# Two-layer transformer trunk: attention, convolution, MLPs and gates with split float32r products

A Trainium2 kernel in Tile, and a series of changes to it. Each change is traced through the code, then its result is given.

The kernel keeps activations transposed, as eight blocks of 128 features by 768 tokens, and runs attention, MLP, gate and convolution stages over them. Most float32 operands are split into a float32r high part, copied by the Scalar engine, and a low part, subtracted by the Vector engine, and the Tensor engine sums three partial products in PSUM. MLP and convolution chunks use a seven-product block scheme (`Weights7`, `Sums`, `Acts`), while the first `PLAIN` chunks multiply directly. Buffers are shared through tags: `S` slots, the six rotating `q` tags of `big`, weight tags such as `whi` and `zhi`, and the PSUM banks A, B and C. Tile derives the waits from reads and writes, and `manual_schedule` blocks keep the written order on the engines they name, with postponed steps held in `pend` and run by `late`.

## The inputs

The reference program's inputs, by name, type and shape:

~~~text
x_prompt: float32 [1, 512, 1024]
x_sample: float32 [1, 256, 1024]
p_prompt: float32 [2, 1, 512, 256]
p_sample: float32 [2, 1, 256, 256]
rel_bias: float32 [32, 16]
attn_w_qkv: float32 [1, 1024, 1536]
attn_w_o: float32 [1, 1024, 1024]
attn_sink: float32 [1, 16]
conv_w_in: float32 [1, 1024, 3072]
conv_w: float32 [1, 3, 1024]
conv_w_out: float32 [1, 1024, 1024]
mlp_w_up: float32 [2, 1024, 4096]
mlp_w_down: float32 [2, 4096, 1024]
ple_w_gate: float32 [2, 1024, 1024]
ple_w_proj: float32 [2, 256, 1024]
norm_mix: float32 [2, 1024]
norm_mlp: float32 [2, 1024]
norm_ple: float32 [2, 1024]
final_norm: float32 [1024]
~~~

## The kernel

This version passes the check below. Parts that the changes do not touch are left out, as marked.

~~~python
import itertools
from contextlib import ExitStack
import numpy as np
import concourse.bass as bass
import concourse.tile as tile
from concourse import mybir
from concourse._compat import with_exitstack
from concourse.masks import make_identity
F32 = mybir.dt.float32
F32R = mybir.dt.float32r
AF = mybir.ActivationFunctionType
ALU = mybir.AluOpType
PSUM = bass.MemoryType.PSUM
DRAM = bass.MemoryType.DRAM
P = 128
D = 1024
KB = D // P
SEQS = (512, 256)
T = sum(SEQS)
HEADS, KV, HD = 16, 4, 64
REP = HEADS // KV
FF = 4096
EPS = 1e-6
NEG = -1e30
CH = 1024
BM, BS, BO, BT, BL = 1, 3, 1, 2, 5
NA = 1
FG = 4
NG = FF // (FG * P)
H = T // 2
SKEW = 511
ROWS = 32
EXP_LN = "natural_log_exp_and_others"
BACC = dict(dynamic_dma_scratch_size=512)
@with_exitstack
def trunk_kernel(ctx: ExitStack, tc: tile.TileContext, a: dict, out: bass.AP):
    nc = tc.nc
    act, dve, pe = nc.scalar, nc.vector, nc.tensor
    const = ctx.enter_context(tc.tile_pool(name="const", bufs=1))
    main = ctx.enter_context(tc.tile_pool(name="main", bufs=1))
    slots = ctx.enter_context(tc.tile_pool(name="slots", bufs=1))
    wp = ctx.enter_context(tc.tile_pool(name="wp", bufs=2))
    stat = ctx.enter_context(tc.tile_pool(name="stat", bufs=1))
    dram = ctx.enter_context(tc.tile_pool(name="dram", bufs=1, space=DRAM))
    act.preload_act_table_set(EXP_LN)
    tmp, turn, shift = None, 0, 0
    vec = const.tile([P, 7 * KB + 3 * KB], F32, name="vec")
    def gain(i, m):
        return vec[:, i * KB + m : i * KB + m + 1]
    def tap(t, m):
        return vec[:, (7 + t) * KB + m : (7 + t) * KB + m + 1]
    sink = const.tile([P, HEADS], F32, name="sink")
    ident = const.tile([P, P], F32, name="ident")
    make_identity(nc, ident[:])
    ones32 = const.tile([P, P], F32, name="ones32")
    dve.memset(ones32[:], 1.0)
    ones = const.tile([P, P], F32R, name="ones")
    dve.tensor_copy(ones[:], ones32[:])
    eps = const.tile([P, 1], F32, name="eps")
    dve.memset(eps[:], EPS)
    def split(hi, lo, src):
        first = act.activation(hi, src, AF.Copy)
        dve.tensor_tensor(lo, src, hi.bitcast(F32), ALU.subtract)
        return first.ins
    def fetch(src):
        raw = wp.tile([P, CH], F32, name="wraw", bufs=3)
        nc.sync.dma_start(raw[:, : src.shape[1]], src)
        return raw
    def weight(src, n, raw=None, tag="w"):
        m = CH if src is None else src.shape[1]
        if raw is None:
            raw = fetch(src)
        pool, bufs = (wp, 2) if tag == "w" else (more, 1)
        hi, lo = (pool.tile([P, CH], F32R, tag=f"{tag}{p}", name=f"{tag}{p}", bufs=bufs) for p in ("hi", "lo"))
        split(hi[:, :m], lo[:, :m], raw[:, :m])
        return blocks(hi[:, :m], n), blocks(lo[:, :m], n)
    BANKS = {"A": 4, "C": 2, "B": 2}
    def bank(tag, name):
        return psum.tile([P, 512], F32, tag=tag, name=name, bufs=BANKS[tag])
# ... lines 80 to 85 left out
    def both(name="mm", tag=None):
        return [t[:, :H] for t in fresh(name, 2, tag)]
    def pieces(ps):
        return [(t, H * i, H * i + H) for i, t in enumerate(ps)]
    def group2(ps, terms, first=True, last=True):
        n = len(terms)
        for i, (wh, wl, xh, xl) in enumerate(terms):
            for j, (w, x) in enumerate(((wh, xh), (wh, xl), (wl, xh))):
                for t, o, e in pieces(ps):
                    pe.matmul(t, lhsT=w, rhs=x[:, o:e], start=first and i == 0 and j == 0, stop=last and i == n - 1 and j == 2)
    def group(ps, terms, tokens=T):
        n = len(terms)
        for i, (wh, wl, xh, xl) in enumerate(terms):
# ... lines 99 to 109 left out
    def slot(i, name, dt=F32R, n=T):
        return (slots if i < 32 else more).tile([P, n], dt, tag=f"S{i}", name=name)
    def big(name, dt=F32):
        nonlocal turn
        if more is None:
            return tmp.tile([P, T], dt, tag="t", name=name)
        turn += 1
        return tmp.tile([P, T], dt, tag=f"q{turn % 6}", name=name, bufs=1)
    def terms_of(w, xs, col=0):
        hi, lo = w
        c = slice(col, col + P)
        return [(wh[:, c], wl[:, c], xh, xl) for wh, wl, xh, xl in zip(hi, lo, *xs)]
    def blocks(t, n):
        m = t.shape[1] // n
        return [t[:, i * m : (i + 1) * m] for i in range(n)]
    class Norm:
        n = T
        def __init__(self, i, name, places, acc, rstd=None):
            self.i, self.name, self.places, self.rplace = i, name, places, rstd
            self.xs = [], []
            self.acc = slot(acc, f"acc_{name}", F32)[:, : self.n]
# ... lines 131 to 144 left out
                dve.tensor_tensor(self.acc, self.acc, sq, ALU.add)
        def temp(self, name, dt=F32):
            if more is not None:
                return big(name, dt)[:, : self.n]
            return tmp.tile([P, T], dt, tag="n", name=name, bufs=3)[:, : self.n]
        aside = temp
        ready = False
        def acc_parts(self):
            ah, al = self.aside("ah", F32R), self.aside("al", F32R)
            self.last = split(ah, al, self.acc)
            return ah, al
        def table(self):
            if not self.ready:
                with tc.issue_after(self.last):
                    act.preload_act_table_set(EXP_LN)
            self.ready = True
        def sum_squares(self, psum, also=None, parts=None, tag=None):
            n = self.n
            ah, al = parts or self.acc_parts()
            terms = [(ones, ah), (ones, al)]
            if also is not None:
                sq = self.temp("sq")
                dve.tensor_tensor(sq, also, also, ALU.mult)
                terms.append((ones32, sq))
            if more is None:
                t = psum.tile([P, 1024], F32, tag="mm", name="ss")
# ... lines 171 to 176 left out
            return out
        def rstd(self, psum, ss=None):
            for step in self.rstd_steps(psum, ss):
                step()
            return self.r
        def rstd_steps(self, psum, ss=None):
            n = self.n
            if ss is None:
                ss = self.sum_squares(psum)
            v, ln, y = (self.aside(name) for name in ("v", "ln", "y"))
            def logs():
                self.table()
                for t, o, e in ss:
                    dve.tensor_scalar(v[:, o:e], t, 1.0 / D, EPS, ALU.mult, ALU.add)
                for t, o, e in ss:
                    act.activation(ln[:, o:e], t, AF.Ln, scale=1.0 / D, bias=eps[:])
                act.activation(y, ln, AF.Exp, scale=-0.5)
                act.activation(ln, y, AF.Square)
            def newton():
                dve.scalar_tensor_tensor(v, ln, -0.5, v, ALU.mult, ALU.mult)
            def result():
                if self.rplace is None:
                    self.r = stat.tile([P, n], F32, tag="rstd", name=f"rstd_{self.name}")[:]
                else:
                    self.r = slot(self.rplace, f"rstd_{self.name}", F32)[:, :n]
                dve.scalar_tensor_tensor(self.r, v, 1.5, y, ALU.add, ALU.mult)
            return [logs, newton, result]
    QS7 = {"w11": "x11", "s1": "t1", "s2": "t2", "w12": "x21", "s3": "t3", "s4": "x22", "w22": "t4"}
    class Norm7(Norm):
        def __init__(self, i, name, places, aside, acc, rstd=None, spare={}):
            super().__init__(i, name, places, acc, rstd)
            self.spare = spare
            self.free, self.x12 = list(places), list(aside)
            self.xs = {k: {} for k in (*QS7.values(), "x12")}
        def place(self):
            return slot(self.free.pop(0), "xs7")
        def aside(self, name, dt=F32):
            if name in self.spare:
                return slot(self.spare[name], name, dt)[:]
            return self.temp(name, dt)
# ... lines 217 to 231 left out
        def block(self, m, xb):
            self.plain_block(m, xb)
            self.square(m, xb)
        def combine(self, m):
            return self.copied(m, m + KB // 2).steps()
        def copied(self, *ms):
            self.q = getattr(self, "q", [])
            for m in ms:
                q = big("q")
                act.activation(q[:], x(m), AF.Copy, scale=gain(self.i, m))
                self.q.append(q)
            if len(self.q) == 2:
                (q1, q2), self.q = self.q, []
                return Sums(q1, q2, [self.free.pop(0) for _ in range(4)], self.xs, m % (KB // 2))
    class Sums:
        def __init__(self, q1, q2, places, xs, m):
            self.q1, self.q2, self.places, self.xs, self.m = q1, q2, places, xs, m
        def keep(self, t, names):
            for j, k in enumerate(names):
                self.xs[k][self.m] = tuple(p[:, j * H : j * H + H] for p in t)
        def t13(self):
            q1, q2 = self.q1, self.q2
            dve.tensor_tensor(q1[:, :H], q1[:, :H], q1[:, H:], ALU.subtract)
            dve.tensor_tensor(q1[:, H:], q2[:, H:], q1[:, H:], ALU.subtract)
        def t42(self):
            q1, q2 = self.q1, self.q2
            dve.scalar_tensor_tensor(q2[:, H:], q1[:, :H], -1.0, q2[:, H:], ALU.mult, ALU.subtract)
            dve.scalar_tensor_tensor(q2[:, :H], q2[:, H:], -1.0, q2[:, :H], ALU.mult, ALU.subtract)
        def high(self, i):
            t = [slot(self.places[2 * i + p], "t7") for p in range(2)]
            act.activation(t[0][:], (self.q1, self.q2)[i][:], AF.Copy)
            self.keep(t, (("t1", "t3"), ("t4", "t2"))[i])
            self.t = self.t + [t] if i else [t]
        def low(self, i):
            hi, lo = self.t[i]
            dve.tensor_tensor(lo[:], (self.q1, self.q2)[i][:], hi[:].bitcast(F32), ALU.subtract)
        def steps(self):
            return [
                self.t13,
                lambda: self.high(0),
                self.t42,
                lambda: self.high(1),
                lambda: self.low(0),
                lambda: self.low(1),
            ]
    class Acts(Sums):
        def highx(self, i):
            q = (self.q1, self.q2)[i]
            if i == 0:
                t = slot(self.places[4], "act")
                self.x1 = t[:, :H], t[:, H:]
                act.activation(t[:, :H], q[:, :H], AF.Copy)
                self.xs["x11"][self.m] = self.x1
            else:
                self.x2 = [slot(self.places[5 + p], "act") for p in range(2)]
                act.activation(self.x2[0][:], q[:], AF.Copy)
                self.keep(self.x2, ("x21", "x22"))
        def lowx(self, i):
            if i == 0:
                hi, lo = self.x1
                dve.tensor_tensor(lo, self.q1[:, :H], hi.bitcast(F32), ALU.subtract)
            else:
                hi, lo = self.x2
                dve.tensor_tensor(lo[:], self.q2[:], hi[:].bitcast(F32), ALU.subtract)
    class Weights7:
        def __init__(self, src1, src2, plain=False):
            self.plain = plain
            self.raw = [fetch(src1), fetch(src2)]
            self.w, self.parts, self.due = {}, {}, set()
            if not plain:
                self.s = [more.tile([P, CH], F32, tag=f"sum{i}", name="sum", bufs=1) for i in range(2)]
        def sums32(self):
            (r1, r2), a = self.raw, self.s[0]
            dve.tensor_tensor(a[:, :512], r1[:, :512], r2[:, :512], ALU.add)
            dve.tensor_tensor(a[:, 512:], a[:, :512], r2[:, 512:], ALU.add)
        def sums14(self):
            (r1, r2), (a, b) = self.raw, self.s
            dve.tensor_tensor(b[:, :512], r2[:, :512], r2[:, 512:], ALU.add)
            dve.tensor_tensor(b[:, 512:], r1[:, 512:], a[:, 512:], ALU.add)
        def high(self, group):
            self.due.add(group)
            names = self.GROUPS[group]
            if group in ("s32", "s14"):
                src = self.s[group == "s14"][:]
            else:
                src = self.raw[group != "direct"][:, CH - 512 * len(names) :]
            n = len(names) * 512
            if group == "s32" or (self.plain and group == "direct"):
                tag = "z"
            else:
                tag = "v" if group == "w22" else None
            if tag is None:
                hi, lo = (wp.tile([P, CH], F32R, name=f"w{p}", bufs=2) for p in ("hi", "lo"))
            else:
                hi, lo = (more.tile([P, n], F32R, tag=f"{tag}{p}", name=f"{tag}{p}", bufs=1) for p in ("hi", "lo"))
            act.activation(hi[:], src, AF.Copy)
            self.parts[group] = hi, lo, src
            for i, k in enumerate(names):
                c = slice(512 * i, 512 * i + 512)
                self.w[k] = hi[:, c], lo[:, c]
        def low(self, group):
            if group not in self.due:
                return
            self.due.remove(group)
            hi, lo, src = self.parts[group]
            dve.tensor_tensor(lo[:], src, hi[:].bitcast(F32), ALU.subtract)
        def split(self, group):
            self.high(group)
            self.low(group)
        GROUPS = {
            "direct": ("w11", "w12"),
            "second": ("w21", "w22"),
            "s32": ("s3", "s2"),
            "s14": ("s1", "s4"),
            "w22": ("w22",),
        }
    def product7(ps, w, key, xs, start, step=P, col=0):
        hi, lo = w.w[key]
        rhs = xs[QS7[key]]
        ks = [(slice(step * i + col, step * i + col + P), rhs[i]) for i in range(512 // step)]
        terms = [(hi[:, c], p) for c, ps_ in ks for p in ps_] + [(lo[:, c], ps_[0]) for c, ps_ in ks]
        for i, (a, b) in enumerate(terms):
            pe.matmul(ps, lhsT=a, rhs=b, start=start and i == 0, stop=i == len(terms) - 1, skip_group_check=True)
    pj = [dram.tile([KB, P, T], F32, name=f"pj{l}") for l in range(2)]
    def mixer_attention():
        s1, s2 = ExitStack(), ExitStack()
        psum = s2.enter_context(tc.tile_pool(name="psK", bufs=3, space=PSUM))
        nonlocal tmp
        ap = s1.enter_context(tc.tile_pool(name="attn", bufs=2))
        tmp = s1.enter_context(tc.tile_pool(name="tmpA", bufs=3))
        KHI, KLO, QS = (0, 1, 4, 8), (2, 3, 5, 9), (6, 7, 14, 15, 10, 11, 12, 13)
        khh, kll, qst = {}, {}, {}
        def pair(j, name, dt=F32):
            return main.tile([P, 2, T], dt, tag=f"x{j}", name=name)
        x = [pair(j, "x_in") for j in range(KB // 2)]
        def xin(m):
            return x[m // 2][:, m % 2, :]
        ET = mybir.EngineType
# ... lines 370 to 373 left out
        def products(terms):
            if not split_products:
                ps = psum.tile([P, 1024], F32, tag="mm", name="mm")
                group(ps, terms)
                yield ps[:, :T], 0, T
                return
            o = 0
            for i, n in enumerate(SEQS):
                ps = psum.tile([P, 512], F32, tag=f"mm{i}", name="mm", bufs=BM)
                group(ps, [(wh, wl, xh[:, o : o + n], xl[:, o : o + n]) for wh, wl, xh, xl in terms], n)
                yield ps[:, :n], o, o + n
                o += n
        def step(l, m, w, part, tag, vector):
            if tag == "L":
                t = ap.tile([P, T], F32, tag="L", name="pjs", bufs=BL)
            else:
                t = big("pjs")
            for ps, o, e in products(terms_of(w, part, col=m % 4 * P)):
                if vector:
                    dve.tensor_copy(t[:, o:e], ps)
                else:
                    act.activation(t[:, o:e], ps, AF.Copy)
            nc.sync.dma_start(pj[l][m], t[:])
        with tc.manual_schedule(engines=order):
            w0 = wp.tile([P, CH], F32, name="wraw", bufs=3)
# ... lines 399 to 410 left out
            rb = ap.tile([32, HEADS], F32, name="rb", bufs=1)
            nc.sync.dma_start(rb[:], a["rel_bias"][:])
            oh = ap.tile([32, 512], F32, tag="bias", name="oh", bufs=2)
            nc.sync.dma_start(oh[:], a["onehot"][:])
            mk = ap.tile([HEADS, 512], F32, tag="bias", name="mk", bufs=2)
            nc.sync.dma_start(mk[:], a["mask"][:].broadcast_to([HEADS, 512]))
            nc.sync.dma_start(sink[:], a["sink"][:].broadcast_to([P, HEADS]))
            hi = wp.tile([P, CH], F32R, name="whi", bufs=2)
            lo = wp.tile([P, CH], F32R, name="wlo", bufs=2)
# ... lines 420 to 435 left out
            bp = psum.tile([P, 512], F32, tag="S", name="bp", bufs=2)
            pe.matmul(bp[:HEADS, :], lhsT=rb[:], rhs=oh[:], start=True, stop=True)
            brow = tmp.tile([HEADS, 512], F32, tag="t", name="brow")
# ... lines 439 to 442 left out
        with s1:
            rawv = [fetch(a["w_v"][:, :T])]
            wq.append(fetch(a["w_q"][1]))
            skew = dram.tile([HEADS, (ROWS + 1) * SKEW], F32, name="skew")
# ... lines 447 to 452 left out
            def keys(c, kps):
                t = big("kt")
                for ps, o, e in kps:
                    dve.tensor_tensor(t[:, o:e], ps, r[:, o:e], ALU.mult)
                hi = big("kh", F32R)
                lo = big("kl", F32R)
                split(hi[:], lo[:], t[:])
                for j in range(2):
                    g = 2 * c + j
                    khh[g], kll[g] = slot(KHI[g], "khh"), slot(KLO[g], "kll")
                    for dst, part in ((khh[g], hi), (kll[g], lo)):
                        for i in range(2):
                            nc.sync.dma_start(
                                dst[64 * i : 64 * i + 64, :].bitcast(F32),
                                part[64 * j : 64 * j + 64, :].bitcast(F32),
                            )
            def queries(c):
                w = wq[0] if c == 0 else weight(a["w_q"][c], KB, raw=wq[1] if c == 1 else None)
                t = big("qt")
                for ps, o, e in products(terms_of(w, xs)):
                    dve.scalar_tensor_tensor(t[:, o:e], ps, HD**-0.5, r[:, o:e], ALU.mult, ALU.mult)
                hi = big("qh", F32R)
                lo = big("ql", F32R)
                split(hi[:], lo[:], t[:])
                for j in range(2):
                    h = 2 * c + j
                    qst[h] = slot(QS[h % 8], "q")
                    for i, part in enumerate((hi, lo)):
                        nc.sync.dma_start(
                            qst[h][64 * i : 64 * i + 64, :].bitcast(F32),
                            part[64 * j : 64 * j + 64, :].bitcast(F32),
                        )
            rc = ap.tile([P, T // P], F32, name="rc", bufs=1)
            rt = psum.tile([P, 512], F32, tag="S", name="rt", bufs=2)
# ... lines 487 to 490 left out
            vv = ap.tile([P, T // P, KV, 2, HD], F32R, name="vv", bufs=1)
# ... lines 492 to 498 left out
            def values(n):
                ps = psum.tile([P, 512], F32, tag="S", name="vp", bufs=2)
# ... lines 501 to 515 left out
            psum = s1.enter_context(tc.tile_pool(name="psA", bufs=BM, space=PSUM))
# ... lines 517 to 520 left out
            def attend(g):
                heads[g] = pair(g, "heads")
                bias = []
                for hp in range(2):
                    b = ap.tile([P, 2, 384], F32, name="bias", bufs=2)
# ... lines 526 to 533 left out
                for s in SEQS:
                    hi_blk = lo_blk + s // P
                    for n in range(lo_blk, hi_blk):
# ... lines 537 to 540 left out
                        mx = ap.tile([P, REP], F32, name="mx")
                        lg = []
                        for hp in range(2):
                            L = ap.tile([P, 2, 384], F32, tag="L", name="L", bufs=BL)
                            for j in range(2):
                                h = REP * g + 2 * hp + j
                                S = psum.tile([P, 512], F32, tag="S", name="S", bufs=BS)
# ... lines 548 to 562 left out
                        nm = ap.tile([P, REP], F32, name="nm")
                        dve.tensor_scalar(nm[:], mx[:], -1.0, None, ALU.mult)
                        es = ap.tile([P, REP], F32, name="es")
                        dve.tensor_tensor(es[:], sink[:, hs], mx[:], ALU.subtract)
                        act.activation(es[:], es[:], AF.Exp)
                        sm = ap.tile([P, REP], F32, name="sm")
# ... lines 569 to 579 left out
                        O = psum.tile([P, 512], F32, tag="O", name="O", bufs=BO)
                        for b in range(nk):
                            pt = psum.tile([P, 512], F32, tag="PT", name="pt", bufs=BT)
# ... lines 583 to 589 left out
                            ph = ap.tile([P, 512], F32R, name="ph", bufs=2)
                            pl = ap.tile([P, 512], F32R, name="pl", bufs=2)
# ... lines 592 to 595 left out
                        ot = ap.tile([64, 512], F32, name="ot", bufs=1)
# ... lines 597 to 604 left out
                    lo_blk = hi_blk
            def split_heads(g):
                for i in range(2):
                    hi, lo = (slot(16 + 8 * p + 2 * g + i, "aos") for p in range(2))
                    split(hi[:], lo[:], heads[g][:, i, :])
                    aos[0].append(hi[:])
                    aos[1].append(lo[:])
            def output_part(m, w, col=0):
                for ps, o, e in products(terms_of(w, aos, col=col)):
                    dve.tensor_tensor(xa[m][:, o:e], xa[m][:, o:e], ps, ALU.add)
            def load_part(m0):
                for m in range(m0, m0 + 4):
                    xa[m] = slot(m, "xa", F32)
                    nc.sync.dma_start(xa[m][:], a["x"][m])
            def first_output():
                load_part(0)
                for j in range(2):
                    w = weight(a["w_o0"][j], 4)
                    for i in range(2):
                        output_part(2 * j + i, w, i * P)
            def second_output():
                split_heads(2)
                load_part(4)
                for m in range(4, KB):
                    output_part(m, weight(a["w_o1"][m - 4], 6))
            def keys1():
                keys(1, products(terms_of(weight(a["w_k"][1], KB), xs)))
            def projected():
                w = weight(a["proj"][1, 0], 2)
                for m in range(KB // 2):
                    step(1, m, w, part1, "t", False)
            part1 = [], []
            def inputs1():
                ps = [pair(2 + p, "p1", F32R) for p in range(2)]
                for k in range(2):
                    t = fetch(a["p"][1, :, k, :])
                    split(ps[0][:, k, :], ps[1][:, k, :], t[:, :T])
                    for p in range(2):
                        part1[p].append(ps[p][:, k, :])
            def begin_output():
                for g in range(2):
                    split_heads(g)
            beside = {
                (0, 5): (inputs1, keys1),
                (1, 5): (projected,),
                (2, 5): (begin_output, first_output),
            }
            for g in range(KV - 1):
                for n in range(2):
                    beside[g, 2 + 2 * n] = (lambda c=2 * g + 2 + n: queries(c),)
            for g in range(KV):
                attend(g)
            second_output()
            split_heads(3)
        return xa, aos
    xa, aos = mixer_attention()
    psum = ctx.enter_context(tc.tile_pool(name="ps", bufs=8, space=PSUM))
    more = ctx.enter_context(tc.tile_pool(name="more", bufs=1))
    tmp = ctx.enter_context(tc.tile_pool(name="tmpB", bufs=1))
    pairs = [main.tile([P, 2, T], F32, tag=f"x{j}", name="x") for j in range(KB // 2)]
    def x(m, o=0, n=T):
        return pairs[m // 2][:, m % 2, o : o + n]
    def add(m, ps, src=None):
        src = x(m) if src is None else src
        for t, o, e in pieces(ps):
            dve.tensor_tensor(x(m)[:, o:e], src[:, o:e], t, ALU.add)
    ET = mybir.EngineType
    PAIRED = [m + i for m in range(KB // 2) for i in (0, KB // 2)]
    def project_add(w, src, norm, first):
        def product(i, wt):
            ps = both()
# ... lines 676 to 678 left out
        def weights(i):
            return weight(w[PAIRED[i]], KB)
        def block(i, ps):
            m = PAIRED[i]
            add(m, ps)
            norm.block(m, x(m))
# ... lines 685 to 729 left out
    def up_chunk(l, u):
        f = 4 * (u // 2) + u % 2
        return Weights7(a["up"][l, f], a["up"][l, f + 2], plain=u < PLAIN[l])
    PLAIN = 2, 2
    def weave(*chains):
        for steps in itertools.zip_longest(*chains):
            for step in steps:
                if step:
                    step()
# ... lines 739 to 752 left out
        def product(m):
            ps = both("pj", "ABCA"[m])
            group2(ps, terms_of(ws[0], part, col=m * P))
            return ps
        return behind, product, ws
    def first_head(norm):
        behind, product, ws = second_inputs(xs0[24:])
        w = [weight(a["w_o0"][2], 4)] * 2
        w2 = weight(a["w_o2"], 2, tag="z")
        def output(m):
            ps = both()
            if m < KB // 2:
                group2(ps, terms_of(w[m], [p[4:] for p in aos], col=m % 2 * P))
            else:
                group2(ps, terms_of(w2, [p[6:] for p in aos], col=(m - 4) * P))
            return ps
        for i, m in enumerate(PAIRED[:6]):
            if i == 1:
                w += [weight(a["w_o0"][3], 4)] * 2
            ps = output(m)
            add(m, ps, xa[m])
            norm.block(m, x(m))
            behind(i)
        return output, product, ws
    def first_tail(norm, places, output, product, ws):
        pjs = []
        def copied(m):
            t = slot(places[m], "pjs", F32)
            for f, o, e in pieces(pjs[m]):
                act.activation(t[:, o:e], f, AF.Copy)
            nc.sync.dma_start(pj[1][KB // 2 + m], t[:])
        norm.ready = True
# ... lines 785 to 787 left out
        pjs.extend(product(m) for m in range(KB // 2))
        add(m6, ps[0], xa[m6])
        norm.plain_block(m6, x(m6))
        norm.square(m6, x(m6))
        c.high("direct")
        add(m7, ps[1], xa[m7])
        norm.plain_block(m7, x(m7))
        c.low("direct")
        norm.square(m7, x(m7))
        copied(0)
        parts = norm.acc_parts()
        s0 = norm.copied(0, 4)
        copied(1)
        s0.t13()
        c.high("second")
        s0.high(0)
        c.low("second")
        copied(2)
        s0.t42()
        s0.high(1)
        s1 = norm.copied(1, 5)
        copied(3)
        s0.low(0)
        s0.low(1)
        return c, up_chunk(0, 1), parts, s1
    def mlp(l, norm, nxt, w, places, early, product=None, begun=None):
# ... lines 814 to 818 left out
        def rectified(t, src, o, e, op):
            dve.scalar_tensor_tensor(t[:, o:e], src, 0.0, r[:, o:e], op, ALU.mult)
        def squared(t):
            act.activation(t[:], t[:], AF.Square)
        def acts_of(u, y1, y2, rest):
            own = places[7 * (u % 2) : 7 * (u % 2) + 7]
            e = Acts(y1, y2, own, groups[u // 2], u % 2)
            if u < 2 * NG - 2:
                return [
                    lambda: squared(rest),
                    lambda: e.highx(0),
                    lambda: (e.highx(1), e.lowx(0), e.lowx(1), e.t13()),
                    e.t42,
                    lambda: e.high(0),
                    lambda: e.high(1),
                    lambda: e.low(0),
                    lambda: e.low(1),
                ]
            def whole(i, q):
                hi, lo = slot(own[2 * i], "act"), slot(own[2 * i + 1], "act")
                split(hi[:], lo[:], q[:])
                groups[u // 2].setdefault("whole", {})[u % 2, i] = hi[:], lo[:]
            return [lambda: squared(rest), lambda: whole(1, y2), lambda: whole(0, y1)]
        def late(n=1):
            for _ in range(n):
                if pend:
                    pend.pop(0)()
        def plain_block(ps, i, w, ks=range(KB)):
            for k in ks:
# ... lines 848 to 850 left out
                for j, (wt, part) in enumerate(((hi, 0), (hi, 1), (lo, 0))):
                    for o in range(2):
# ... lines 853 to 858 left out
                        )
        def up_begun(u, w, make, then):
            nonlocal r
            v, parts, *sums = begun
# ... lines 863 to 883 left out
        def up_first(ps, w, v, parts, s1):
            nonlocal r
            plain_block(ps[0], 0, w, range(4))
            ss = norm.sum_squares(psum, parts=parts, tag="C")
            plain_block(ps[0], 0, w, range(4, KB))
            plain_block(ps[1], 1, w)
            logs, newton, result = norm.rstd_steps(psum, ss)
            logs()
            s1.t13()
            s1.t42()
            s1.high(0)
            s1.high(1)
            newton()
            s2 = norm.copied(2, 6)
            result()
            r = norm.r
            s1.low(0)
            s1.low(1)
            v.high("direct")
            s2.t13()
            s2.high(0)
            v.low("direct")
            s2.t42()
            s2.high(1)
            s3 = norm.copied(3, 7)
            s2.low(0)
            s2.low(1)
            y = [big(f"y{i + 1}") for i in range(2)]
            for i in range(2):
                for o in range(2):
                    rectified(y[i], ps[i][o], H * o, H * o + H, ALU.max)
                if i == 0:
                    s3.t13()
                    s3.high(0)
                    squared(y[0])
                    s3.t42()
                    s3.high(1)
                    v.high("second")
                    s3.low(0)
                    s3.low(1)
                    v.low("second")
            pend.extend(acts_of(0, *y, y[1]))
            return v
        def up_plain(u, w, make, then):
            nonlocal r, parts
            ps = [both(f"p{i + 1}", {0: "AA", 1: "BC"}.get(u, "AA")[i]) for i in range(2)]
            known = r is not None
            y1 = y2 = None
            def rects(*which):
                for i, o in which:
                    rectified((y1, y2)[i], ps[i][o], H * o, H * o + H, ALU.max)
            order = [(i, ks, (0, 1)) for i in range(2) for ks in ((0, 6), (6, 8))]
            if known or parts:
                order = [(i, (0, 8), (o,)) for i in range(2) for o in (1, 0)]
            for n, (i, ks, sides) in enumerate(order):
                for k in range(*ks):
                    m, h = PAIRED[k] % (KB // 2), PAIRED[k] // (KB // 2)
                    c = slice(P * m, P * m + P)
                    hi, lo = w.w[f"w{i + 1}{h + 1}"]
                    for j, (wt, part) in enumerate(((hi, 0), (hi, 1), (lo, 0))):
                        for o in sides:
                            pe.matmul(
                                ps[i][o],
                                lhsT=wt[:, c],
                                rhs=xs[f"x{h + 1}{1 + o}"][m][part],
                                start=k == 0 and j == 0,
                                stop=k == KB - 1 and j == 2,
                            )
                if n == 0:
                    v = make()
                    if not known and not parts:
                        parts = norm.acc_parts()
                        norm.table()
                    rest, pend[:] = pend[:4], pend[4:]
                    split2 = [lambda: v.split("second")] if v.plain else []
                    soon = v.plain and len(todo) and product
                    weave(split2 + [lambda: v.split("direct")] if soon else [])
                    weave(rest, norm.combine(todo.pop(0)) if todo else [], [] if soon else split2)
                    if product and not known:
                        ss = norm.sum_squares(psum, parts=parts, tag="C")
                elif n == 1:
                    if not product and not known:
                        ss = norm.sum_squares(psum, parts=parts, tag="C")
                    if v.plain and not soon:
# ... lines 968 to 987 left out
        def up(u, w, make, then):
            first = u == PLAIN[l]
            w.low("s32")
            w.split("s14")
            if not first:
                late()
            v = make()
            seven = isinstance(v, Weights7)
            a = bank("A", "a")[:, :H]
            product7(a, w, "w11", xs, True)
            if not first:
                late()
            c = bank("A" if first else "C", "c")[:, :H]
            act.activation(c, a, AF.Copy)
            late(3 if first else 1)
            w.split("w22")
            late()
            b = bank("A" if first else "B", "b")[:, :H]
            product7(b, w, "s3", xs, True)
            p = big("p")[:, :H]
            act.activation(p, b, AF.Copy)
            if seven:
                v.sums32()
            product7(a, w, "s2", xs, False)
            d = bank("B", "d")[:, :H]
            act.activation(d, a, AF.Copy)
            late(2)
            if seven:
                v.sums14()
# ... lines 1017 to 1037 left out
            return v
        def down(g, h, w, make, then):
            xg = groups[g]
            top, low = ([x(4 * h + 2 * i + s) for s in range(2)] for i in range(2))
            def products(ts, key, start):
                for s, t in enumerate(ts):
                    product7(t, w, key, xg, start, 2 * P, s * P)
            def copies(tag, src):
# ... lines 1046 to 1048 left out
                return out
            def added(dst, o, src, op):
                for t, f in zip(dst, src):
                    dve.tensor_tensor(t[:, o : o + H], t[:, o : o + H], f, op)
# ... lines 1053 to 1109 left out
        with tc.manual_schedule(engines={ET.Activation, ET.PE, ET.DVE}):
            for i, (job, *args) in enumerate(jobs):
                def make():
                    if i + 1 == len(jobs):
                        return None
                    what, *n = jobs[i + 1]
                    if what is not down:
                        return up_chunk(l, *n)
                    k = (KB // 2) * n[0] + 2 * n[1]
                    return Weights7(a_down[k], a_down[k + 1])
# ... lines 1120 to 1142 left out
    def ple(norm, nxt):
        def place(m):
            return more.tile([P, CH], F32, tag=("sum0", "sum1", "zhi")[PAIRED.index(m) % 3], name="pr", bufs=1)
        def product(m, w):
            return gate(w, norm.xs, 0, T)
        def weights(i):
            return weight(a["gate"][0, PAIRED[i]], KB)
        def steps(i, gp):
            m = PAIRED[i]
            pr = place(m)
            nc.sync.dma_start(pr[:, :T], pj[0][m])
            t = big("gt")
            def times():
                for ps, o, e in gp:
                    dve.tensor_tensor(t[:, o:e], ps, r[:, o:e], ALU.mult)
            def sigmoid():
                nxt.gated = act.activation(t[:], t[:], AF.Sigmoid).ins
            def added():
                dve.tensor_tensor(t[:], pr[:, :T], t[:], ALU.mult)
                dve.tensor_tensor(x(m), x(m), t[:], ALU.add)
            return times, sigmoid, added, lambda: nxt.block(m, x(m))
# ... lines 1164 to 1224 left out
    def last_ple(norm, full, rest, prs, ys, finals):
# ... lines 1226 to 1240 left out
        def product(fin, m):
            return gate(ws[m], norm.xs, fin.o, fin.n)
        def block(fin, m, gp=None):
            return gated(1, m, gp or product(fin, m), r, fin.o, fin.n, fin, prs)
# ... lines 1245 to 1251 left out
        outs = [more.tile([P, CH], F32, tag=tag, name="o", bufs=1) for tag in ("sum0", "sum1", "zhi", "zlo")]
        left = list(range(KB))
        adds = []
        def gate_of(m):
# ... lines 1256 to 1261 left out
            return t, pr
        def added(m, t, pr):
            dve.tensor_tensor(t[:, :s1], pr[:, :s1], t[:, :s1], ALU.mult)
            dve.tensor_tensor(x(m, s0, s1), x(m, s0, s1), t[:, :s1], ALU.add)
        def squared(m):
            if m == 0:
                return act.activation(second.acc, x(m, s0, s1), AF.Square)
            sq = second.temp("sq")
            act.activation(sq, x(m, s0, s1), AF.Square)
            adds.append(lambda: dve.tensor_tensor(second.acc, second.acc, sq, ALU.add))
# ... lines 1272 to 1277 left out
        ET = mybir.EngineType
        with tc.manual_schedule(engines={ET.Activation, ET.PE, ET.DVE}):
# ... lines 1280 to 1315 left out
            for yb, (m, n) in zip(held, groups):
                dve.tensor_tensor(yb, yb, rf[:, None, :].broadcast_to([P, n, s1]), ALU.mult)
                nc.sync.dma_start(out[m : m + n, :, s0:].rearrange("m p t -> p m t"), yb)
    def conv_weights(kind, p, plain=False):
        f = (KB, 2 * KB, 0)[kind] + p
        return Weights7(a["w_in"][f], a["w_in"][f + KB // 2], plain)
    def mixer_conv(norm, w, v, norm_parts, held, finals, places, nxt):
        xs = norm.xs
        s0, s1 = SEQS
        Z = T + 3
# ... lines 1326 to 1333 left out
        parts_of = iter(places)
        def late(n=1):
            for _ in range(n):
                if pend:
                    pend.pop(0)()
        def split_out(m):
            hi, lo = (slot(next(parts_of), "ys") for _ in range(2))
            split(hi[:], lo[:], done.pop(m)[:])
            ys[0][m], ys[1][m] = hi[:], lo[:]
        def taps(i, p):
            m, n = p + i * (KB // 2), T + 1
            yr = []
            def second(t):
                dve.scalar_tensor_tensor(y[i][:, :n], z[i][:, t : t + n], tap(t, m), y[i][:, :n], ALU.mult, ALU.add)
            def times():
                yr.append(big("yr"))
                kept["yr", i] = yr[0]
                dve.tensor_tensor(yr[0][:, :s0], y[i][:, :s0], norm.r[:, :s0], ALU.mult)
# ... lines 1352 to 1358 left out
        def zpart(i, src, o, e, at=0):
            k = 1 + (o >= s0)
            dve.tensor_tensor(z[i][:, o + k : e + k], kept["c", i][:, o:e], src[:, o - at : e - at], ALU.mult)
# ... lines 1362 to 1377 left out
        def low(kind, p, ps, q, o):
            if o:
                kept["low"] = big("low")
            t = kept["low"]
            dve.tensor_tensor(t[:, o : o + H], ps, q, ALU.add)
            if o:
                return
            if kind == 0:
                kept["c", 1] = t
                dve.tensor_tensor(t[:], t[:], r2[:], ALU.mult)
            elif kind == 1:
                zpart(1, t, 0, s0)
                zpart(1, t, s0, T)
                after.extend(taps(1, p))
            else:
                f = big("b2") if p == KB // 2 - 1 else slot(finals.pop(0), "b", F32)
                done[p + KB // 2] = f
                after.append(
                    lambda: dve.scalar_tensor_tensor(f[:], t[:], -1.0, kept["yr", 1][:], ALU.mult, ALU.mult)
                )
        def plain(w):
# ... lines 1399 to 1414 left out
            def squares():
                act.activation(r2[:], norm.r, AF.Square)
                first(0)
            def first(i):
                kept["c", i] = big(f"c{i + 1}")
                for o in range(2):
# ... lines 1421 to 1425 left out
        a_out = a["w_out"]
        def seven(kind, p, w, make, first, last):
            busy = kind == 2
            w.low("s32")
# ... lines 1430 to 1473 left out
        ET = mybir.EngineType
        with tc.manual_schedule(engines={ET.Activation, ET.PE, ET.DVE}):
            for i, (kind, p) in enumerate(jobs):
                def make():
                    return conv_weights(*jobs[i + 1]) if i + 1 < len(jobs) else None
                if i == 0:
# ... lines 1480 to 1488 left out
        def __init__(self, o, n, acc, rstd):
            self.o, self.n = o, n
            super().__init__(6, f"final{o}", (), acc, rstd)
# ... lines 1492 to 1533 left out
def _layout(i):
    c = np.ascontiguousarray
    f = {k: np.asarray(v) for k, v in i.items()}
    def cols(w):
        k, m = w.shape
        return c(w.reshape(k // P, P, m // P, P).transpose(2, 1, 0, 3).reshape(m // P, P, k))
    def rows(w, n, step):
        k, m = w.shape
        g = k // (n * P)
# ... lines 1543 to 1574 left out
def kernel(**inputs):
# ... lines 1576 to 1579 left out
    for name, v in _layout(inputs).items():
        arrays[f"in_{name}"] = v
        args[name] = nc.dram_tensor(f"in_{name}", v.shape, mybir.dt.from_np(v.dtype), kind="ExternalInput").ap()
    out = nc.dram_tensor("out", (KB, P, T), F32, kind="ExternalOutput").ap()
# ... lines 1584 to 1590 left out
~~~

## The check

Each version is built for the chip and then run in the instruction-level simulator with its race detector on. The run must end, and the outputs must be finite and agree with the reference within bounds. A version can fail by a data race (a PSUM bank conflict among them), a semaphore race, a deadlock, NaN or inf, wrong values, a read of memory that it has not written, or a refusal by the build. The simulator fills memory that was never written with NaN and refuses most reads of bytes that still belong to an earlier tile. Tile gives a tile its slot at its first write; tiles of one tag take their slots in the order in which the code first writes them, while other ready work may be reordered; a deadlock over slots is found when the kernel is built.

## Change 1, to the kernel above

~~~diff
--- before.py
+++ after.py
@@ -297,6 +297,7 @@
         def __init__(self, src1, src2, plain=False):
             self.plain = plain
             self.raw = [fetch(src1), fetch(src2)]
+            self.src = src1, src2
             self.w, self.parts, self.due = {}, {}, set()
             if not plain:
                 self.s = [more.tile([P, CH], F32, tag=f"sum{i}", name="sum", bufs=1) for i in range(2)]
@@ -329,6 +330,12 @@
             for i, k in enumerate(names):
                 c = slice(512 * i, 512 * i + 512)
                 self.w[k] = hi[:, c], lo[:, c]
+        def added(self, group):
+            self.high(group)
+            self.due.remove(group)
+            hi, lo, _ = self.parts[group]
+            act.activation(lo[:], hi[:].bitcast(F32), AF.Copy, scale=-1.0)
+            nc.gpsimd.dma_start(lo[:], self.src[group == "second"], accum_op=ALU.add)
         def low(self, group):
             if group not in self.due:
                 return
@@ -629,10 +636,12 @@
                     output_part(m, weight(a["w_o1"][m - 4], 6))
             def keys1():
                 keys(1, products(terms_of(weight(a["w_k"][1], KB), xs)))
-            def projected():
-                w = weight(a["proj"][1, 0], 2)
-                for m in range(KB // 2):
-                    step(1, m, w, part1, "t", False)
+            projw = []
+            def projected(n):
+                if n == 0:
+                    projw.append(weight(a["proj"][1, 0], 2))
+                for m in range(2 * n, 2 * n + 2):
+                    step(1, m, projw[0], part1, "t", False)
             part1 = [], []
             def inputs1():
                 ps = [pair(2 + p, "p1", F32R) for p in range(2)]
@@ -641,17 +650,17 @@
                     split(ps[0][:, k, :], ps[1][:, k, :], t[:, :T])
                     for p in range(2):
                         part1[p].append(ps[p][:, k, :])
-            def begin_output():
-                for g in range(2):
-                    split_heads(g)
             beside = {
                 (0, 5): (inputs1, keys1),
-                (1, 5): (projected,),
-                (2, 5): (begin_output, first_output),
+                (1, 4): (lambda: projected(0),),
+                (1, 5): (lambda: projected(1),),
+                (2, 4): (lambda: split_heads(1),),
+                (2, 5): (first_output,),
             }
             for g in range(KV - 1):
                 for n in range(2):
-                    beside[g, 2 + 2 * n] = (lambda c=2 * g + 2 + n: queries(c),)
+                    beside[g, 1 + 2 * n] = (lambda c=2 * g + 2 + n: queries(c),)
+            beside[2, 1] += (lambda: split_heads(0),)
             for g in range(KV):
                 attend(g)
             second_output()
@@ -766,7 +775,8 @@
             else:
                 group2(ps, terms_of(w2, [p[6:] for p in aos], col=(m - 4) * P))
             return ps
-        for i, m in enumerate(PAIRED[:6]):
+        order = [m ^ KB // 2 for m in PAIRED]
+        for i, m in enumerate(order[:6]):
             if i == 1:
                 w += [weight(a["w_o0"][3], 4)] * 2
             ps = output(m)
@@ -799,9 +809,8 @@
         s0 = norm.copied(0, 4)
         copied(1)
         s0.t13()
-        c.high("second")
+        c.added("second")
         s0.high(0)
-        c.low("second")
         copied(2)
         s0.t42()
         s0.high(1)
@@ -897,12 +906,11 @@
             s2 = norm.copied(2, 6)
             result()
             r = norm.r
+            v.added("direct")
             s1.low(0)
             s1.low(1)
-            v.high("direct")
             s2.t13()
             s2.high(0)
-            v.low("direct")
             s2.t42()
             s2.high(1)
             s3 = norm.copied(3, 7)
@@ -918,10 +926,9 @@
                     squared(y[0])
                     s3.t42()
                     s3.high(1)
-                    v.high("second")
+                    v.added("second")
                     s3.low(0)
                     s3.low(1)
-                    v.low("second")
             pend.extend(acts_of(0, *y, y[1]))
             return v
         def up_plain(u, w, make, then):
@@ -949,7 +956,29 @@
                                 start=k == 0 and j == 0,
                                 stop=k == KB - 1 and j == 2,
                             )
-                if n == 0:
+                if begun and n == 0:
+                    v = make()
+                elif begun and n == 1:
+                    steps, pend[:] = pend[:], []
+                    steps[0]()
+                    v.sums32()
+                    steps[1]()
+                    steps[2]()
+                    v.split("direct")
+                    steps[3]()
+                    steps[4]()
+                    v.split("s32")
+                    y1, y2 = big("y1"), big("y2")
+                    rects((0, 1), (0, 0))
+                    steps[5]()
+                    v.sums14()
+                    squared(y1)
+                elif begun and n == 2:
+                    rects((1, 1))
+                elif begun:
+                    rects((1, 0))
+                    pend.extend(steps[6:] + acts_of(u, y1, y2, y2))
+                elif n == 0:
                     v = make()
                     if not known and not parts:
                         parts = norm.acc_parts()
@@ -999,7 +1028,7 @@
                 late()
             c = bank("A" if first else "C", "c")[:, :H]
             act.activation(c, a, AF.Copy)
-            late(3 if first else 1)
+            late(5 if first else 1)
             w.split("w22")
             late()
             b = bank("A" if first else "B", "b")[:, :H]
~~~

The change forms some weight low parts by accumulating DMA, reschedules the attention side work and the first chunks' steps, and swaps each pair in `first_head`'s block order. Two things are to be checked: whether `split_heads(0)` can take S16, S17, S24 and S25 with `queries(7)` still to come, and whether `norm.acc` is initialised by the first block that `order` visits.

`queries(7)` stands at `beside[2, 3]` and `split_heads(0)` at `beside[2, 1]`. The split writes S16, S17, S24 and S25, and an earlier tile there keeps its slot until its last reader, `queries(7)` included. `queries(7)` writes S12 and S13 and reads no `aos`. `with s1:` stands beside the `manual_schedule` block, not inside it, so ready work passes a waiting split and no circle forms.

`PAIRED` is 0, 4, 1, 5, 2, 6, 3, 7. `//` binds before `^`, so `order` is 4, 0, 5, 1, 6, 2, 7, 3, and `norm.block(4, x(4))` comes first. `self.acc` is a slot that nothing has filled. `square` receives the block number besides the data, and the line `dve.tensor_tensor(self.acc, self.acc, sq, ALU.add)` before `temp`, by its content the end of `square`, sits in a nested arm. `squared` prints the same pattern, with a plain write under `if m == 0:`. The passing order begins at 0, so block 0 starts the sum.

Block 4 therefore adds into `norm.acc` before any write, reading bytes that still belong to the slot's earlier tile. Block 0 then overwrites that sum, so a chip would lose block 4's squares too.

Verdict: it reads memory that it has not written, or goes out of bounds.

Result: the version read memory that it had not written, or went out of bounds.

~~~text
RuntimeError: Attempt to read data for sbuf tensor acc_mlp0_3328 (id: 514) accessed memory that's potentially conflicting with
  - q_1803 (line 111, id: 276)
~~~

## Change 2, to the kernel above

~~~diff
--- before.py
+++ after.py
@@ -297,6 +297,7 @@
         def __init__(self, src1, src2, plain=False):
             self.plain = plain
             self.raw = [fetch(src1), fetch(src2)]
+            self.src = src1, src2
             self.w, self.parts, self.due = {}, {}, set()
             if not plain:
                 self.s = [more.tile([P, CH], F32, tag=f"sum{i}", name="sum", bufs=1) for i in range(2)]
@@ -329,6 +330,12 @@
             for i, k in enumerate(names):
                 c = slice(512 * i, 512 * i + 512)
                 self.w[k] = hi[:, c], lo[:, c]
+        def added(self, group):
+            self.high(group)
+            self.due.remove(group)
+            hi, lo, _ = self.parts[group]
+            act.activation(lo[:], hi[:].bitcast(F32), AF.Copy, scale=-1.0)
+            nc.gpsimd.dma_start(lo[:], self.src[group == "second"], accum_op=ALU.add)
         def low(self, group):
             if group not in self.due:
                 return
@@ -799,9 +806,8 @@
         s0 = norm.copied(0, 4)
         copied(1)
         s0.t13()
-        c.high("second")
+        c.added("second")
         s0.high(0)
-        c.low("second")
         copied(2)
         s0.t42()
         s0.high(1)
@@ -897,12 +903,11 @@
             s2 = norm.copied(2, 6)
             result()
             r = norm.r
+            v.added("direct")
             s1.low(0)
             s1.low(1)
-            v.high("direct")
             s2.t13()
             s2.high(0)
-            v.low("direct")
             s2.t42()
             s2.high(1)
             s3 = norm.copied(3, 7)
@@ -918,10 +923,9 @@
                     squared(y[0])
                     s3.t42()
                     s3.high(1)
-                    v.high("second")
+                    v.added("second")
                     s3.low(0)
                     s3.low(1)
-                    v.low("second")
             pend.extend(acts_of(0, *y, y[1]))
             return v
         def up_plain(u, w, make, then):
@@ -949,7 +953,29 @@
                                 start=k == 0 and j == 0,
                                 stop=k == KB - 1 and j == 2,
                             )
-                if n == 0:
+                if begun and n == 0:
+                    v = make()
+                elif begun and n == 1:
+                    steps, pend[:] = pend[:], []
+                    steps[0]()
+                    v.sums32()
+                    steps[1]()
+                    steps[2]()
+                    v.split("direct")
+                    steps[3]()
+                    steps[4]()
+                    v.split("s32")
+                    y1, y2 = big("y1"), big("y2")
+                    rects((0, 1), (0, 0))
+                    steps[5]()
+                    v.sums14()
+                    squared(y1)
+                elif begun and n == 2:
+                    rects((1, 1))
+                elif begun:
+                    rects((1, 0))
+                    pend.extend(steps[6:] + acts_of(u, y1, y2, y2))
+                elif n == 0:
                     v = make()
                     if not known and not parts:
                         parts = norm.acc_parts()
@@ -999,7 +1025,7 @@
                 late()
             c = bank("A" if first else "C", "c")[:, :H]
             act.activation(c, a, AF.Copy)
-            late(3 if first else 1)
+            late(5 if first else 1)
             w.split("w22")
             late()
             b = bank("A" if first else "B", "b")[:, :H]
~~~

The change forms some weight low parts as a negated copy plus an accumulating DMA, and gives `up_plain` its own step sequence when `begun` is set. Two things are to be checked: whether every `lo` holds source minus `hi` before a matmul reads it, and whether the `pend` steps run before their `big` buffers and the `zhi`/`zlo` slots are reused.

`high` fills `hi` from all 1024 columns of the raw tile, since `CH - 512 * len(names)` is 0. The Scalar engine writes `lo` as minus `hi`, and the DMA adds `self.src[group == "second"]`, the source of that raw tile. The Trainium skill's DMA page gives accumulation and casts to the GpSimd queue, which issues it. Tile orders copy, DMA and matmul through `lo`; `self.due.remove(group)` stops a second `low`.

`v.added("direct")` takes `zhi` and `zlo` after chunk 0's `plain_block` calls. `up_first` sets `r`, so `up_plain` has four groups, and only `n` 0 and 1 read `w11` and `w12`. `v.split("s32")` follows them.

`up_first` ends with six `big` calls, so chunk 1's `y1` and `y2` reuse the tags of `s2`, whose `low` steps stand earlier. Six of chunk 0's eight steps run in `up_plain`; two join chunk 1's eight. `late(5 if first else 1)` runs those two and three more before `w.split("w22")` and `big("p")`. Ordinary chunks run up to 1 + 1 + 1 of at most eight there. At most five steps remain either way for the unchanged rest of `up`.

Verdict: it passes the check.

Result: the version passed the check.

## Change 3, to the kernel above

~~~diff
--- before.py
+++ after.py
@@ -614,7 +614,7 @@
                     dve.tensor_tensor(xa[m][:, o:e], xa[m][:, o:e], ps, ALU.add)
             def load_part(m0):
                 for m in range(m0, m0 + 4):
-                    xa[m] = slot(m, "xa", F32)
+                    xa[m] = slot((24, 25, 16, 17, 4, 5, 6, 7)[m], "xa", F32)
                     nc.sync.dma_start(xa[m][:], a["x"][m])
             def first_output():
                 load_part(0)
@@ -629,10 +629,12 @@
                     output_part(m, weight(a["w_o1"][m - 4], 6))
             def keys1():
                 keys(1, products(terms_of(weight(a["w_k"][1], KB), xs)))
-            def projected():
-                w = weight(a["proj"][1, 0], 2)
-                for m in range(KB // 2):
-                    step(1, m, w, part1, "t", False)
+            projw = []
+            def projected(n):
+                if n == 0:
+                    projw.append(weight(a["proj"][1, 0], 2))
+                for m in range(2 * n, 2 * n + 2):
+                    step(1, m, projw[0], part1, "t", False)
             part1 = [], []
             def inputs1():
                 ps = [pair(2 + p, "p1", F32R) for p in range(2)]
@@ -641,17 +643,17 @@
                     split(ps[0][:, k, :], ps[1][:, k, :], t[:, :T])
                     for p in range(2):
                         part1[p].append(ps[p][:, k, :])
-            def begin_output():
-                for g in range(2):
-                    split_heads(g)
             beside = {
                 (0, 5): (inputs1, keys1),
-                (1, 5): (projected,),
-                (2, 5): (begin_output, first_output),
+                (1, 4): (lambda: projected(0),),
+                (1, 5): (lambda: projected(1),),
+                (2, 4): (lambda: split_heads(1),),
+                (2, 5): (first_output,),
             }
             for g in range(KV - 1):
                 for n in range(2):
-                    beside[g, 2 + 2 * n] = (lambda c=2 * g + 2 + n: queries(c),)
+                    beside[g, 1 + 2 * n] = (lambda c=2 * g + 2 + n: queries(c),)
+            beside[2, 1] += (lambda: split_heads(0),)
             for g in range(KV):
                 attend(g)
             second_output()
@@ -766,7 +768,8 @@
             else:
                 group2(ps, terms_of(w2, [p[6:] for p in aos], col=(m - 4) * P))
             return ps
-        for i, m in enumerate(PAIRED[:6]):
+        order = [m ^ KB // 2 for m in PAIRED]
+        for i, m in enumerate(order[:6]):
             if i == 1:
                 w += [weight(a["w_o0"][3], 4)] * 2
             ps = output(m)
~~~

The change moves four `xa` tiles to other slots, spreads `projected`, `queries` and `split_heads` over earlier blocks, and swaps each pair in `first_head`'s order. Two things are to be checked: whether S16, S17, S24 and S25 can pass to `aos` and then `xa` without waiting on readers that need the new tile, and whether `norm.acc` is initialised by the first block visited.

`split_heads(0)` writes its `aos` tiles to S16 and S17 (high) and S24 and S25 (low), one slot per tag. `load_part(0)` now puts `xa[0]` to `xa[3]` in S24, S25, S16 and S17. Each load waits for the last reader of the `aos` tile there: `output_part` for m = 0 to 3 in `first_output`, then m = 4 to 7 in `second_output`.

`output_part(0)` fills its PSUM tiles, which stay held until `dve.tensor_tensor(xa[m][:, o:e], xa[m][:, o:e], ps, ALU.add)` reads them. That add needs `xa[0]`. `psA` gives a product tag `BM` = 1 slot, so `output_part(1)` cannot start its matmuls. They read S24, so its `aos` tile is never released, and `xa[0]` is never loaded. The circle is load, `aos` release, second product, bank, first add, load. S25, S16 and S17 close the same way.

`order` begins at 4, while the passing order starts the sum in `norm.acc` at block 0. That is a second fault, an add into an unwritten sum, but it shows only in a run, and the build meets the slot circle first.

Verdict: it deadlocks.

Result: the version deadlocked.

~~~text
DeadlockException: Deadlock detected!
Tile xa_2571 (needed by I-2572, InstDMACopy from kernel.py::618) is waiting for a slot of tag 'S16' of pool 'slots' (bufs=1); all of that tag's slots are held by aos_2223.
Tile xa_2573 (needed by I-2574, InstDMACopy from kernel.py::618) is waiting for a slot of tag 'S17' of pool 'slots' (bufs=1); all of that tag's slots are held by aos_2227.
Tile xa_2567 (needed by I-2568, InstDMACopy from kernel.py::618) is waiting for a slot of tag 'S24' of pool 'slots' (bufs=1); all of that tag's slots are held by aos_2224.
Tile xa_2569 (needed by I-2570, InstDMACopy from kernel.py::618) is waiting for a slot of tag 'S25' of pool 'slots' (bufs=1); all of that tag's slots are held by aos_2228.
[cut]
~~~

## Change 4, on top of change 2

~~~diff
--- before.py
+++ after.py
@@ -953,9 +953,9 @@
                                 start=k == 0 and j == 0,
                                 stop=k == KB - 1 and j == 2,
                             )
-                if begun and n == 0:
+                if n == 0 and begun:
                     v = make()
-                elif begun and n == 1:
+                    y1, y2 = big("y1"), big("y2")
                     steps, pend[:] = pend[:], []
                     steps[0]()
                     v.sums32()
@@ -965,13 +965,14 @@
                     steps[3]()
                     steps[4]()
                     v.split("s32")
-                    y1, y2 = big("y1"), big("y2")
-                    rects((0, 1), (0, 0))
-                    steps[5]()
-                    v.sums14()
-                    squared(y1)
-                elif begun and n == 2:
-                    rects((1, 1))
+                elif begun and n < 3:
+                    if n == 1:
+                        rects((0, 1), (0, 0))
+                        steps[5]()
+                        v.sums14()
+                        squared(y1)
+                    else:
+                        rects((1, 1))
                 elif begun:
                     rects((1, 0))
                     pend.extend(steps[6:] + acts_of(u, y1, y2, y2))
~~~

The change moves five pending steps, `v.sums32()` and the splits of "direct" and "s32" from after the second matmul group of `up_plain` to after the first. Two things are to be checked: whether the "s32" tiles can take `zhi` and `zlo` with second-group reads of `w11` and `w12` still to come, and whether those matmuls wait on nothing queued behind that split.

`up_first` has set `r`, so `order` holds four groups: output 0 with side 1, then side 0, then output 1 with side 1, then side 0. Output 0 reads `w11` and `w12`, the plain chunk's "direct" pair in `zhi` and `zlo`, one slot each. `v.split("s32")` is now written after group 0, with group 1 still to read that pair. A tile is released only after all its accessors, so the "s32" copy and subtraction wait for group 1's last matmul and overwrite nothing early.

Group 1 writes `ps[0][0]` and reads `xs` and `w`, all made before this loop. The moved steps read and rewrite chunk 0's `y` tiles in SBUF and write activation slots; `sums32` and the splits write tiles of `v`. None produces an operand of group 1 or holds its bank, so PE goes through it while ACT and DVE wait, and the slots come free.

The move crosses no other PE work. `rects((0, 1), (0, 0))` stays after group 1. No `big` call lies between the old and new place of `y1` and `y2`, so their tags are unchanged.

Verdict: it passes the check.

Result: the version passed the check.

## Change 5, to the kernel above

~~~diff
--- before.py
+++ after.py
@@ -148,7 +148,7 @@
                 return big(name, dt)[:, : self.n]
             return tmp.tile([P, T], dt, tag="n", name=name, bufs=3)[:, : self.n]
         aside = temp
-        ready = False
+        ready = begun = False
         def acc_parts(self):
             ah, al = self.aside("ah", F32R), self.aside("al", F32R)
             self.last = split(ah, al, self.acc)
@@ -187,9 +187,9 @@
             def logs():
                 self.table()
                 for t, o, e in ss:
+                    act.activation(ln[:, o:e], t, AF.Ln, scale=1.0 / D, bias=eps[:])
+                for t, o, e in ss:
                     dve.tensor_scalar(v[:, o:e], t, 1.0 / D, EPS, ALU.mult, ALU.add)
-                for t, o, e in ss:
-                    act.activation(ln[:, o:e], t, AF.Ln, scale=1.0 / D, bias=eps[:])
                 act.activation(y, ln, AF.Exp, scale=-0.5)
                 act.activation(ln, y, AF.Square)
             def newton():
@@ -265,6 +265,10 @@
         def low(self, i):
             hi, lo = self.t[i]
             dve.tensor_tensor(lo[:], (self.q1, self.q2)[i][:], hi[:].bitcast(F32), ALU.subtract)
+        def added(self, i):
+            hi, lo = self.t[i]
+            act.activation(lo[:], hi[:].bitcast(F32), AF.Copy, scale=-1.0)
+            nc.gpsimd.dma_start(lo[:], (self.q1, self.q2)[i][:], accum_op=ALU.add)
         def steps(self):
             return [
                 self.t13,
@@ -297,6 +301,7 @@
         def __init__(self, src1, src2, plain=False):
             self.plain = plain
             self.raw = [fetch(src1), fetch(src2)]
+            self.src = src1, src2
             self.w, self.parts, self.due = {}, {}, set()
             if not plain:
                 self.s = [more.tile([P, CH], F32, tag=f"sum{i}", name="sum", bufs=1) for i in range(2)]
@@ -329,6 +334,13 @@
             for i, k in enumerate(names):
                 c = slice(512 * i, 512 * i + 512)
                 self.w[k] = hi[:, c], lo[:, c]
+        def added(self, group):
+            self.high(group)
+            self.due.remove(group)
+            hi, lo, _ = self.parts[group]
+            act.activation(lo[:], hi[:].bitcast(F32), AF.Copy, scale=-1.0)
+            src = self.src[group != "direct"]
+            nc.gpsimd.dma_start(lo[:], src[:, src.shape[1] - lo.shape[1] :], accum_op=ALU.add)
         def low(self, group):
             if group not in self.due:
                 return
~~~

The change issues the `Ln` activations before the `tensor_scalar` operations in `logs`, and adds a `begun` attribute, a stored `src` and two `added` methods. Two things are to be checked: whether `v`, `ln` and `y` still get slots and right values when `ln` is written first, and whether the added names leave every existing call and lookup unchanged.

`v, ln, y = (self.aside(name) for name in ("v", "ln", "y"))` is untouched, so `big` hands out the same tags in the same order, and spare slots keep their own tags. Before `more` exists all three share tag `n` with `bufs=3`. There `ln` now takes its slot before `v`. The earlier holders `ah` and `al` were read by the matmuls that made `ss`, and both first writes read `ss`, so three slots are free for three tiles.

The `Ln` reads `t` and `eps`; the `tensor_scalar` reads `t`. Neither reads the other's output. Two engines reading one PSUM bank must be kept apart, which Tile does; DVE now follows ACT. The ACT work ahead of the `Ln` was written earlier, so nothing waits backwards. `newton` still sees ss/D + EPS in `v` and y squared in `ln`.

`begun` in `mlp` is a parameter, which a class attribute does not shadow. The printed functions named `added` are local ones, while the new ones are methods of `Sums` and `Weights7` with no printed call. `self.src` only stores the two arguments.

Verdict: it passes the check.

Result: the version passed the check.

## Change 6, on top of change 2

~~~diff
--- before.py
+++ after.py
@@ -148,7 +148,7 @@
                 return big(name, dt)[:, : self.n]
             return tmp.tile([P, T], dt, tag="n", name=name, bufs=3)[:, : self.n]
         aside = temp
-        ready = False
+        ready = begun = False
         def acc_parts(self):
             ah, al = self.aside("ah", F32R), self.aside("al", F32R)
             self.last = split(ah, al, self.acc)
@@ -187,9 +187,9 @@
             def logs():
                 self.table()
                 for t, o, e in ss:
+                    act.activation(ln[:, o:e], t, AF.Ln, scale=1.0 / D, bias=eps[:])
+                for t, o, e in ss:
                     dve.tensor_scalar(v[:, o:e], t, 1.0 / D, EPS, ALU.mult, ALU.add)
-                for t, o, e in ss:
-                    act.activation(ln[:, o:e], t, AF.Ln, scale=1.0 / D, bias=eps[:])
                 act.activation(y, ln, AF.Exp, scale=-0.5)
                 act.activation(ln, y, AF.Square)
             def newton():
@@ -265,6 +265,10 @@
         def low(self, i):
             hi, lo = self.t[i]
             dve.tensor_tensor(lo[:], (self.q1, self.q2)[i][:], hi[:].bitcast(F32), ALU.subtract)
+        def added(self, i):
+            hi, lo = self.t[i]
+            act.activation(lo[:], hi[:].bitcast(F32), AF.Copy, scale=-1.0)
+            nc.gpsimd.dma_start(lo[:], (self.q1, self.q2)[i][:], accum_op=ALU.add)
         def steps(self):
             return [
                 self.t13,
@@ -335,7 +339,8 @@
             self.due.remove(group)
             hi, lo, _ = self.parts[group]
             act.activation(lo[:], hi[:].bitcast(F32), AF.Copy, scale=-1.0)
-            nc.gpsimd.dma_start(lo[:], self.src[group == "second"], accum_op=ALU.add)
+            src = self.src[group != "direct"]
+            nc.gpsimd.dma_start(lo[:], src[:, src.shape[1] - lo.shape[1] :], accum_op=ALU.add)
         def low(self, group):
             if group not in self.due:
                 return
@@ -343,7 +348,8 @@
             hi, lo, src = self.parts[group]
             dve.tensor_tensor(lo[:], src, hi[:].bitcast(F32), ALU.subtract)
         def split(self, group):
-            self.high(group)
+            if group not in self.parts:
+                self.high(group)
             self.low(group)
         GROUPS = {
             "direct": ("w11", "w12"),
~~~

The change issues `Ln` before `tensor_scalar` in `logs`, slices the accumulating DMA's source by the width of `lo`, lets `split` skip a `high` already done, and adds a `begun` attribute and `Sums.added`. Two things are to be checked: whether `added` reads exactly the columns that `high` copied, and whether `v` and `ln` get slots and right values in the new order.

`high` copies `self.raw[group != "direct"][:, CH - 512 * len(names) :]`. `added` is called with "direct" and "second", each of two names, so `lo` has 1024 columns and the slice of raw starts at 0. `fetch` fills `src.shape[1]` columns and `high` reads all 1024, so the source is 1024 wide and `src.shape[1] - lo.shape[1]` is 0. `group != "direct"` picks index 0 or 1 for raw and source alike. The DMA therefore adds exactly the words that `hi` was copied from.

In `logs`, `ln` is written first. The tags come from the unchanged line that makes `v`, `ln` and `y`; under the shared tag `n` there are three slots, and `ah` and `al` have been read once `ss` exists. `Ln` and `tensor_scalar` both read only `ss` and constants, so `newton` receives the same `v` and `ln`.

The printed `split` calls name groups not yet copied on that object, so `high` still runs before `low`. `begun` inside `mlp` is a parameter, not the attribute, and no printed line calls `added` on a `Sums`.

Verdict: it passes the check.

Result: the version passed the check.
